# A change to a kernel

A Trainium2 kernel in Tile for eight cores. Each change is traced through the code before it is run; then its result is given, and at the end why.

## The inputs

From the reference program:

~~~python
D_MODEL = 1024
BATCH = 1
SEQ = 2048
DEPTH = 1
CHUNK = 64
WINDOW = 128
WINDOW_CHUNKS = WINDOW // CHUNK
N_Q_HEADS = 8
N_KV_HEADS = 2
Q_PER_KV = N_Q_HEADS // N_KV_HEADS
HEAD_DIM = 64
ATTN_WIDTH = N_Q_HEADS * HEAD_DIM
KV_WIDTH = N_KV_HEADS * HEAD_DIM
SSM_WIDTH = D_MODEL // 2
SSM_GROUP = 16
SSM_GROUPS = SSM_WIDTH // SSM_GROUP
SSM_STATE = 64
DT_MIN = 1e-3
DT_MAX = 1e-1
N_BRANCHES = 2
IN_WIDTH = ATTN_WIDTH + 2 * KV_WIDTH + SSM_WIDTH + N_BRANCHES * D_MODEL
D_FF = 2816
CONV_WIDTH = 3
REL_BUCKETS = 32
REL_MAX_DIST = 128
RMS_EPS = 1e-6
NEG_INF = -1e30
kernel_name = "hybrid_swa_sink_s5_convffn_block"
~~~

The reference program's inputs, by name, type and shape, before any split over the cores:

~~~text
x: bfloat16 [1, 2048, 1024]
w_in: bfloat16 [1, 1024, 3328]
attn_sinks: bfloat16 [1, 8]
w_attn_branch: bfloat16 [1, 512, 1024]
lam_re: bfloat16 [1, 32, 64]
lam_im: bfloat16 [1, 32, 64]
log_dt: bfloat16 [1, 32]
ssm_b_re: bfloat16 [1, 32, 64, 16]
ssm_b_im: bfloat16 [1, 32, 64, 16]
ssm_c_re: bfloat16 [1, 32, 16, 64]
ssm_c_im: bfloat16 [1, 32, 16, 64]
ssm_d: bfloat16 [1, 512]
w_glu: bfloat16 [1, 512, 512]
b_glu: bfloat16 [1, 512]
w_ssm_branch: bfloat16 [1, 512, 1024]
w_out: bfloat16 [1, 1024, 1024]
rel_bias: bfloat16 [32, 8]
norm_mix: bfloat16 [1, 1024]
norm_ffn: bfloat16 [1, 1024]
w_up: bfloat16 [1, 1024, 5632]
conv_w: bfloat16 [1, 3, 5632]
conv_b: bfloat16 [1, 5632]
w_down: bfloat16 [1, 2816, 1024]
norm_final: bfloat16 [1024]
~~~

## The kernel

This version passes the check below. Parts that the changes do not touch are left out, as marked.

~~~python
import math
import ml_dtypes
import numpy as np
import concourse.bass as bass
from concourse import mybir
from concourse import replica_groups as rgp
from concourse.libnrt import CoreAddress
ALL = ("core_a", "core_b", "hbm")
BF = mybir.dt.bfloat16
F32 = mybir.dt.float32
ALU = mybir.AluOpType
ACT = mybir.ActivationFunctionType
AX = mybir.AxisListType
ET = mybir.EngineType
D = 1024
KT = 8
TOK = 256
DFF = 2816
FT = 22
EPS = 1e-6
NEG = -1e30
T = 8
NCH = 256
GROUP = [list(range(8))]
def input_shard_spec():
    return {
        "x": (None, ALL, None),
        "lam_re": (None, ALL, None),
        "lam_im": (None, ALL, None),
        "log_dt": (None, ALL),
        "ssm_b_re": (None, ALL, None, None),
        "ssm_b_im": (None, ALL, None, None),
        "ssm_c_re": (None, ALL, None, None),
        "ssm_c_im": (None, ALL, None, None),
        "ssm_d": (None, ALL),
    }
def _t5_bucket(rel):
    nb, max_exact = 16, 8
    bucket = (rel > 0).astype(np.int32) * nb
    n = np.abs(rel)
    large = max_exact + (
        np.log(np.maximum(n, 1) / max_exact) / np.log(128 / max_exact) * (nb - max_exact)
    ).astype(np.int32)
    large = np.minimum(large, nb - 1)
    return bucket + np.where(n < max_exact, n, large)
def _bc(ap, axis, n):
    a = ap.unsqueeze(axis)
    shape = list(a.shape)
    shape[axis] = n
    return a.broadcast_to(shape)
def kernel(tc, ins, outs):
    nc = tc.nc
    out = outs[0]
    A = {k: ins[k][tuple(slice(None) for _ in ins[k].shape)] for k in ins}
    dve, act, pool_e, pe = nc.vector, nc.scalar, nc.gpsimd, nc.tensor
    bfn = ml_dtypes.bfloat16
    ident_t = nc.inline_tensor(np.eye(128, dtype=np.float32).astype(bfn), name="c_ident")
    ctab = np.zeros((128, NCH + 320), np.float32)
    ctab[:, 0:NCH] = np.arange(NCH)
    rel = np.arange(320) - 191
    ctab[_t5_bucket(rel), NCH + np.arange(320)] = 1.0
    ctab_t = nc.inline_tensor(ctab.astype(bfn), name="c_tab")
    ptab = np.zeros((8, 64, 3), np.float32)
    for r in range(1, 8):
        for p in range(2):
            ptab[r, (r - 1) * 2 + p, p] = 1.0
    ptab[0, :, 2] = NEG
    ptab_t = nc.inline_tensor(ptab.astype(bfn), name="c_ptab")
    bias_dram = nc.dram_tensor("bias_scratch", [64, 8, 320], BF)
    from contextlib import ExitStack
    with ExitStack() as es:
# ... lines 72 to 75 left out
        cur = [mixer.enter_context(tc.sbuf_pool(name="mk", bufs=2))]
        ps = es.enter_context(tc.psum_pool(name="ps", bufs=8))
        es.enter_context(nc.allow_non_contiguous_dma("small parameter loads"))
        def sb(name, shape, dt=F32):
            return cp.tile(shape, dt, name=name)
        def mb(name, shape, dt=F32):
            return mp.tile(shape, dt, name=name)
        def pst(shape, dt=F32, name="pt"):
            return ps.tile(shape, dt, name=name, tag="ps")
        def wk(shape, dt=F32, tag="wk", bufs=2):
            return cur[0].tile(shape, dt, name=tag, tag=tag, bufs=bufs)
        man = es.enter_context(ExitStack())
        man.enter_context(tc.manual_schedule(engines={ET.PE, ET.DVE, ET.Activation, ET.SP, ET.Pool}))
        NP = 9
        x_sb = sb("x_sb", [128, 2, D], BF)
        xv = A["x"][0].rearrange("(t p) d -> p t d", p=128)
        ident = sb("ident", [128, 128], BF)[:]
        iota = mb("iota", [128, NCH], BF)[:]
        onehot = mb("onehot", [32, 320], BF)[:]
        vec_n = mb("vec_n", [8, 128], BF)
        vec_m = mb("vec_m", [12, 128], BF)
        lam_re = mb("lam_re", [128, 2], BF)
        lam_im = mb("lam_im", [128, 2], BF)
        ldt = mb("ldt", [128, 2], BF)
        nc.scalar.dma_start(out=ident, in_=ident_t[:, :])
        nc.sync.dma_start(out=x_sb[:, 0, :], in_=xv[:, 0, :])
        nc.sync.dma_start(out=x_sb[:, 1, :], in_=xv[:, 1, :])
        nc.scalar.dma_start(out=vec_n[:], in_=A["norm_mix"].rearrange("o (k p) -> (o k) p", p=128))
        ldv = A["log_dt"][0:1, :].rearrange("o (a b) -> o b a", b=2)
        for b in range(2):
            nc.gpsimd.dma_start(
                out=ldt[64 * b : 64 * b + 64, :], in_=ldv[:, b, :].broadcast_to([64, 2])
            )
        relb = mb("relb", [32, 8], BF)
        nc.gpsimd.dma_start(out=relb[:], in_=A["rel_bias"][:, :])
        nc.gpsimd.dma_start(out=onehot, in_=ctab_t[0:32, NCH:])
        nc.gpsimd.dma_start(out=iota, in_=ctab_t[:, 0:NCH])
        mhalf = sb("mhalf", [128, 1])
        pool_e.memset(mhalf[:], -0.5)
        zz = mb("zz", [128, 512], BF)
        dve.memset(zz[:], 0.0)
        ones = sb("ones", [128, 128])
        dve.memset(ones[:], 1.0)
        pidv = dve.partition_id()
        prev = dve.snap((pidv + 7) % 8)
        warm = sb("warm", [128, 1])
        act.activation(warm[:], ones[:, 0:1], ACT.Exp)
        ss = mb("ss", [128, 4])
        dve.memset(ss[:], 0.0)
        gx = mb("gx", [128, 2, 2, T, 64], BF)
        dve.memset(gx[:], 0.0)
        ca = mb("ca", [128, 2, 2, NP, 64], BF)
        dve.memset(ca[:], 0.0)
        lall = mb("lall", [128, 8, 64], BF)
        dve.memset(lall[0:64, 0, :], 0.0)
        hst = mb("hst", [128, 2, 2, NCH + 1], BF)
        dve.memset(hst[:, :, :, 0:1], 0.0)
        qpi = mb("qpi", [128, 1])
        dve.memset(qpi[:], math.pi / 2)
        bias = mb("bias", [128, 2, 8, 128], BF)
        def wchunk(view, pool=None, **kw):
            w = (pool or wp).tile([128, 2048], BF, name="w", **(kw or dict(tag="w")))
            k = view.shape[1]
            nc.sync.dma_start(out=w[:].rearrange("p (k n) -> p k n", k=k), in_=view)
            return w[:].rearrange("p (k n) -> p k n", k=k)
        win_v = A["w_in"][0].rearrange("(k p) n -> p k n", p=128)
        def win_chunk(c):
            return wchunk(win_v[:, :, c * 256 : (c + 1) * 256])
        br = mb("br", [128, 2, 16], BF)
        bi = mb("bi", [128, 2, 16], BF)
        w_kv = win_chunk(2)
        w_u = [win_chunk(3), win_chunk(4)]
        nc.sync.dma_start(out=lam_re[:], in_=A["lam_re"][0].rearrange("(a b) p -> (b p) a", b=2))
        nc.sync.dma_start(out=lam_im[:], in_=A["lam_im"][0].rearrange("(a b) p -> (b p) a", b=2))
        nc.sync.dma_start(out=br[:], in_=A["ssm_b_re"][0].rearrange("(a b) p c -> (b p) a c", b=2))
        nc.sync.dma_start(out=bi[:], in_=A["ssm_b_im"][0].rearrange("(a b) p c -> (b p) a c", b=2))
        c2 = mb("c2", [64, 2, 2, 64], BF)
        for j, nm in enumerate(("ssm_c_re", "ssm_c_im")):
            v = A[nm][0].rearrange("g c p -> (g c) p")
            for dup in range(2):
                nc.sync.dma_start(out=c2[:, j, dup, :], in_=v)
        w_q = [wchunk(win_v[:, 4 * i : 4 * i + 4, 0:512]) for i in range(2)]
        w_g = [win_chunk(5)]
        dsk = mb("dsk", [64, 1], BF)
        nc.sync.dma_start(out=dsk[:], in_=A["ssm_d"].rearrange("o c -> c o"))
        w_g.append(win_chunk(6))
        sink_b = mb("sink_b", [128, 8], BF)
        nc.sync.dma_start(out=sink_b[:], in_=A["attn_sinks"][0:1, :].broadcast_to([128, 8]))
        nc.sync.dma_start(out=vec_m[0:8, :], in_=A["norm_ffn"].rearrange("o (k p) -> (o k) p", p=128))
        nc.sync.dma_start(out=vec_m[8:12, :], in_=A["b_glu"].rearrange("o (k p) -> (o k) p", p=128))
        cv_n = sb("cv_n", [44, 4, 128], BF)
        nc.sync.dma_start(out=cv_n[:, 0:3, :], in_=A["conv_w"][0].rearrange("j (k p) -> k j p", p=128))
        nc.sync.dma_start(out=cv_n[:, 3, :], in_=A["conv_b"].rearrange("o (k p) -> (o k) p", p=128))
        def rstd_of(ss, ss_b, name):
            r = sb(name, [128, 1])
            dve.tensor_scalar(r[:], ss, ss_b, D * EPS, ALU.add, ALU.add)
            pool_e.tensor_tensor(r[:], r[:], mhalf[:], ALU.pow)
            return r
        wz = pst([128, 512])
        def pe_warm(n):
            for _ in range(n):
                pe.matmul(wz[:], zz[:, 0:128], zz[:], start=True, stop=True)
        pe_warm(5)
        xps = [pst([128, 4, TOK], BF) for _ in range(2)]
        for t in range(2):
            for k in range(KT):
                pe.transpose(xps[k // 4][:, k % 4, t * 128 : (t + 1) * 128], x_sb[:, t, k * 128 : (k + 1) * 128], ident)
            if t == 0:
                vps = pst([128, 8], BF)
                pe.transpose(vps[:], vec_n[0:8, :], ident[0:8, 0:8])
        pe_warm(2)
        gmix = sb("gmix", [128, 8])
        dve.tensor_copy(gmix[:], vps[:])
        jn0 = wk([128, D], BF, "junk0", 1)
        jn1 = wk([128, D], BF, "junk1", 1)
        act.activation(jn0[:], x_sb[:, 0, :], ACT.Square, accum_out=ss[:, 0:1])
        act.activation(jn0[:, 0:512], x_sb[:, 1, 0:512], ACT.Square, accum_out=ss[:, 2:3])
        rs = [rstd_of(ss[:, 0:1], ss[:, 1:2], "rs0")]
        dve.scalar_tensor_tensor(
            jn1[:, 512:], x_sb[:, 1, 512:], 1.0, x_sb[:, 1, 512:], ALU.mult, ALU.mult, accum_out=ss[:, 3:4]
        )
        rs.append(rstd_of(ss[:, 2:3], ss[:, 3:4], "rs1"))
        TWO_PI = 6.283185
        MAGIC = 12582912.0
        dt = mb("dt", [128, 2])
        xh = mb("xh", [128, KT, TOK], BF)
        xl = wk([128, KT, TOK], BF, "a4", 1)
        xg = wk([128, KT * TOK], F32, "xg", 1)[:].rearrange("p (k t) -> p k t", k=KT)
        def x_hi(eng, k):
            src = xps[k // 4][:, k % 4, :]
            if eng is act:
                act.activation(xh[:, k, :], src, ACT.Copy, scale=gmix[:, k : k + 1])
            else:
                dve.tensor_scalar(xh[:, k, :], src, gmix[:, k : k + 1], None, ALU.mult)
        for k in (1, 3, 5, 6, 7):
            x_hi(act, k)
        for k in (0, 2):
            x_hi(dve, k)
        dg = wk([128, TOK], F32, "qf", 4)[:].rearrange("p (t n) -> p t n", t=2)
        for t in range(2):
            dve.tensor_scalar(dg[:, t, :], ident, rs[t][:], 32.0, ALU.mult, ALU.mult)
        x_hi(dve, 4)
        rs32 = [mb(f"rs32{t}", [128, 1]) for t in range(2)]
        rrow = mb("rrow", [128, TOK])
        hT = mb("hT", [128, KT, TOK], BF)
        k_ps = pst([128, TOK])
        rrow_p = pst([128, TOK])
        KO = (1, 0, 3, 2, 5, 6, 7, 4)
        def k_mm(lo, ks, first, last):
            for k in ks:
                pe.matmul(k_ps[:], w_kv[:, k, 0:128], (xh, xl)[lo][:, k, :], start=first == (lo, k), stop=last == (lo, k))
        k_mm(0, KO[:6], (0, 1), None)
        for t in range(2):
            pe.matmul(rrow_p[:, t * 128 : (t + 1) * 128], ones[:], dg[:, t, :], start=True, stop=True)
        k_mm(0, KO[6:], None, None)
        dve.tensor_copy(rrow[:], rrow_p[:])
        v_sb = mb("v_sb", [128, 4, 128], BF)
        v_ps = pst([128, 2, 128])
        for t in (1, 0):
            for k in KO:
                pe.matmul(
                    v_ps[:, t, :], xh[:, k, t * 128 : (t + 1) * 128], w_kv[:, k, 128:256],
                    start=k == KO[0], stop=k == KO[-1],
                )
        for k in range(KT):
            act.activation(xg[:, k, :], xps[k // 4][:, k % 4, :], ACT.Copy, scale=gmix[:, k : k + 1])
            pool_e.tensor_tensor(xl[:, k, :], xg[:, k, :], xh[:, k, :], ALU.subtract)
            dve.tensor_tensor(hT[:, k, :], xg[:, k, :], rrow[:], ALU.mult)
        for t in range(2):
            dve.tensor_scalar(rs32[t][:], rs[t][:], 32.0, None, ALU.mult)
        ups = []
        def u_mm(c):
            ups.extend(pst([128, TOK]) for _ in range(2))
            for k in range(KT):
                for m in (2 * c, 2 * c + 1):
                    pe.matmul(
                        ups[m][:], w_u[c][:, k, (m % 2) * 128 : (m % 2) * 128 + 128], hT[:, k, :],
                        start=k == 0, stop=k == KT - 1,
                    )
        u_mm(0)
        bp = pst([8, 320])
        pe.matmul(bp[:], relb[:], onehot, start=True, stop=True)
        u_mm(1)
        bv = mb("bv", [8, 320], BF)
        act.activation(bv[:], bp[:], ACT.Copy)
        nc.gpsimd.dma_start(out=bias_dram[:, :, :].rearrange("q h k -> h q k"), in_=_bc(bv[:], 1, 64))
        pid = nc.gpsimd.partition_id()
        ptab_s = sb("ptab_s", [64, 3], BF)
        nc.gpsimd.dma_start(out=ptab_s[:], in_=ptab_t[bass.ds(pid, 1), :, :].rearrange("o k n -> (o k) n"))
        act.activation(dt[:], ldt[:], ACT.Exp)
        xr = mb("xr", [128, 2])
        phi = mb("phi", [128, 2])
        lr = mb("lr", [128, 2])
        li = mb("li", [128, 2])
        t2 = mb("t2", [128, 2])
        t3 = mb("t3", [128, 2])
        dve.tensor_tensor(xr[:], lam_re[:], dt[:], ALU.mult)
        dve.scalar_tensor_tensor(phi[:], lam_im[:], 1.0 / (2.0 * math.pi), dt[:], ALU.mult, ALU.mult)
        kx = mb("kx", [128, 2, NP])
        kc = mb("kc", [128, 2, 2, NP])
        for a in range(2):
            dve.tensor_scalar(kx[:, a, :], iota[:, 0:NP], xr[:, a : a + 1], None, ALU.mult)
        dve.tensor_scalar(t2[:], phi[:], MAGIC, MAGIC, ALU.add, ALU.subtract)
        mag = mb("mag", [128, 2, NP])
        xm = mb("xm", [128, 2])
        dve.tensor_scalar(xm[:], xr[:], 1.0, None, ALU.min)
        dve.tensor_tensor(phi[:], phi[:], t2[:], ALU.subtract)
        th = mb("th", [128, 2])
        act.activation(mag[:], kx[:], ACT.Exp)
        act.activation(th[:], xm[:], ACT.Tanh, scale=0.5)
        dve.tensor_copy(lr[:], lam_re[:])
        dve.tensor_copy(li[:], lam_im[:])
        for a in range(2):
            dve.tensor_scalar(kc[:, 0, a, :], iota[:, 0:NP], phi[:, a : a + 1], None, ALU.mult)
        rk = mb("rk", [128, 2, NP])
        rot = mb("rot", [128, 2, 2, NCH])
        den = mb("den", [128, 2])
        dve.tensor_tensor(den[:], lr[:], lr[:], ALU.mult)
        dve.tensor_scalar(rk[:], kc[:, 0], MAGIC, MAGIC, ALU.add, ALU.subtract)
        dve.tensor_tensor(t2[:], li[:], li[:], ALU.mult)
        dve.tensor_tensor(kc[:, 0], kc[:, 0], rk[:], ALU.subtract)
        act.activation(kc[:, 1], kc[:, 0], ACT.Abs)
        sc_k = mb("sc_k", [128, 2, 2, NP])
        act.activation(sc_k[:, 0], kc[:, 0], ACT.Sin, scale=TWO_PI)
        act.activation(sc_k[:, 1], kc[:, 1], ACT.Sin, scale=-TWO_PI, bias=qpi[:])
        shf = mb("shf", [128, 2])
        act.activation(shf[:], phi[:], ACT.Sin, scale=TWO_PI / 2)
        dve.tensor_tensor(den[:], den[:], t2[:], ALU.add)
        rr = wk([128, 2, NCH], F32, "rw", 1)
        for a in range(2):
            dve.tensor_scalar(rot[:, 0, a, :], iota, kc[:, 0, a, 8:9], None, ALU.mult)
        dve.reciprocal(den[:], den[:])
        dve.tensor_scalar(rr[:], rot[:, 0], MAGIC, MAGIC, ALU.add, ALU.subtract)
        dve.tensor_tensor(rot[:, 0], rot[:, 0], rr[:], ALU.subtract)
        act.activation(rot[:, 1], rot[:, 0], ACT.Abs)
        ES, EC = rot[:, 0], rot[:, 1]
        u_send = wk([128, 1024], BF, "xsend", 1)[:].rearrange("p (r s c) -> p r s c", r=8, s=4)
        u_recv = mb("u_recv", [128, 8, 4, 32], BF)
        for m in (0, 2, 1, 3):
            for hf in range(2):
                src = ups[m][64 * hf : 64 * hf + 64, :].rearrange("p (c j s) -> p s j c", j=4, s=2)
                for s_ in range(2):
                    dst = u_send[64 * (1 - s_) : 64 * (1 - s_) + 64, 2 * m + hf]
                    if m % 2 == 1:
                        dve.tensor_copy(dst, src[:, s_])
                    else:
                        act.activation(dst, src[:, s_], ACT.Copy)
        tick = mb("tick", [1, 16], BF)
        nc.sync.dma_start(out=tick[:, 0:8], in_=u_send[0:1, 7, 3, 0:8])
        k_recv = mb("k_recv", [128, 8, 128], BF)
        v_recv = mb("v_recv", [64, 8, 128], BF)
        coll = ExitStack()
        cc = coll.enter_context(
            tc.collective(replica_groups=GROUP, shared_outs=[u_recv[:], k_recv[:], v_recv[:]], sems=2)
        )
        s_u, s_kv = cc.sems
        inc_u = cc.remote_dma_broadcast_einops(
            u_recv[:].rearrange("p r s c -> p r (s c)"),
            u_send.rearrange("p r s c -> p r (s c)"),
            remote_sem=s_u,
            rearrange="R p S f -> S p R f",
        )
        base = bias_dram[:, :, :]
        toep = bass.AP(base.tensor, 127, [[8 * 320 - 1, 64], [320, 8], [1, 128]])
        for h0 in (0, 64):
            nc.gpsimd.dma_start(out=bias[h0 : h0 + 64, 1], in_=toep)
        qT = mb("qT", [128, 2, 4, TOK], BF)
        w_qp = wk([128, 4096], BF, "a8", 1)[:].rearrange("p (k m kv d) -> p k m kv d", k=KT, m=4, kv=2)
        kk = mb("kk", [128, 2, 64 + TOK], BF)
        k_mm(1, range(KT), None, (1, KT - 1))
        kf = wk([128, TOK], F32, "qf", 4)
        dve.tensor_tensor(kf[:], k_ps[:], rrow[:], ALU.mult)
        act.activation(kk[:, 0, 64:], kf[:], ACT.Copy)
        for t in range(2):
            act.activation(v_sb[:, 2 * t + 1, :], v_ps[:, t, :], ACT.Copy, scale=rs32[t][:])
        act.activation(ES, ES, ACT.Sin, scale=TWO_PI)
        act.activation(EC, EC, ACT.Sin, scale=-TWO_PI, bias=qpi[:])
        cst = mb("cst", [128, 2, 2, 16])
        for ri in range(2):
            ctp = pst([128, 64], BF)
            pe.transpose(ctp[:], c2[:, ri].rearrange("p a b -> p (a b)"), ident[0:64, 0:64])
            for b in range(2):
                P = slice(64 * b, 64 * b + 64)
                act.activation(
                    cst[P, ri], ctp[P, :].rearrange("p (a b c) -> p b a c", a=2, b=2)[:, b], ACT.Copy,
                    scale=(1.0, -1.0)[ri],
                )
        def q_mm(m):
            p = pst([128, TOK])
            for j in range(2 * KT):
                k = j % KT
                src = (xh, xl)[j // KT]
                lw = w_qp[:, k, m].rearrange("p kv d -> p (kv d)")
                pe.matmul(p[:], lw, src[:, k, :], start=j == 0, stop=j == 2 * KT - 1)
            return p
        def q_out(m, p):
            qf = wk([128, TOK], F32, "qf", 4)
            dve.scalar_tensor_tensor(qf[:], p[:], 0.125, rrow[:], ALU.mult, ALU.mult)
            act.activation(qT[:, 0, m, :], qf[:], ACT.Copy)
            return qf
        def q_lo(m, qf):
            pool_e.tensor_tensor(qT[:, 1, m, :], qf[:], qT[:, 0, m, :], ALU.subtract)
        attnT = mb("attnT", [128, 4, TOK], BF)
        mx = mb("mx", [128, 2, 8])
# ... lines 380 to 383 left out
        def att_mm(t):
            lg = [pst([128, 4, 128]) for _ in range(2)]
            lgs[t] = lg
            for m in range(4):
                for n, (qi, ki) in enumerate(((0, 0), (1, 0), (0, 1))):
                    for c in range(2):
                        for kv in range(2):
                            R = slice(64 * kv, 64 * kv + 64)
# ... lines 392 to 396 left out
        def att_max(t):
            ls = wk([128, KT * TOK], F32, "xg", 1)[:, 0:1024] if t == 0 else wk([128, 1024], F32, "ls1", 1)[:]
            ls = ls.rearrange("p (h k) -> p h k", h=8)
            lg = lgs[t]
# ... lines 401 to 411 left out
        def att_exp(t, hs):
            pb, ls = pbs[t]
            for h_ in hs:
                act.activation(
                    pb[:, h_, :], ls[:, h_, :], ACT.Exp, bias=mx[:, t, h_ : h_ + 1],
                    accum_out=sm[:, t, h_ : h_ + 1],
                )
            if 7 in hs:
                act.activation(esk[:, t, :], esk[:, t, :], ACT.Exp)
        def att_norm(t):
            pb = pbs[t][0]
            dve.tensor_tensor(sm[:, t, :], sm[:, t, :], esk[:, t, :], ALU.add)
            dve.tensor_scalar(sm[:, t, :], sm[:, t, :], 0.5, None, ALU.mult)
            dve.reciprocal(sm[:, t, :], sm[:, t, :])
            for h_ in range(8):
                dve.tensor_scalar(pb[:, h_, :], pb[:, h_, :], sm[:, t, h_ : h_ + 1], None, ALU.mult)
        def att_tr(t):
            pb = pbs[t][0]
            p1 = pst([128, 8, 128], BF)
            for h_ in range(8):
                pe.transpose(p1[:, h_, :], pb[:, h_, :], ident)
            pt1 = wk([128, 8, 128], BF, "pt1", 2)
            dve.tensor_copy(pt1[:], p1[:])
            return pt1
        def att_out(t, pt1):
            o = pst([128, 4, 128])
            for kv in range(2):
                C = slice(64 * kv, 64 * kv + 64)
                for c in range(2):
                    for m in range(4):
                        pe.matmul(
                            o[C, m, 64 * c : 64 * c + 64], v_sb[:, 2 * t + c, C],
                            pt1[:, 4 * kv + m, 64 * c : 64 * c + 64], start=True, stop=True,
                        )
            dve.tensor_copy(attnT[:, :, t * 128 : (t + 1) * 128], o[:])
        gates = mb("gates", [128, 16, TOK], BF)
        def gate(m):
            p = pst([128, TOK])
            w = w_g[m // 2]
            for k in range(KT):
                pe.matmul(p[:], w[:, k, (m % 2) * 128 : (m % 2) * 128 + 128], hT[:, k, :], start=k == 0, stop=k == KT - 1)
            act.activation(gates[:, m, :], p[:], ACT.Tanh, scale=0.5)
        for m in range(4):
            gate(m)
        fills = []
        for i in range(2):
            for kv in range(2):
                fills.append(
                    lambda i=i, kv=kv: dve.tensor_copy(
                        w_qp[:, 4 * i : 4 * i + 4, :, kv, :],
                        w_q[i].rearrange("p k (kv m d) -> p kv k m d", kv=2, m=4)[:, kv],
                    )
                )
        v_send = mb("v_send", [64, 128], BF)
        k_send = mb("k_send", [128, 2, 64], BF)
        fills += [
            lambda: dve.tensor_tensor(kk[:, 1, 64:], kf[:], kk[:, 0, 64:], ALU.subtract),
            lambda: dve.tensor_copy(v_send[:], v_sb[64:128, 3, :]),
            lambda: dve.tensor_copy(k_send[:], kk[:, :, TOK:]),
# ... lines 471 to 474 left out
        def fill():
            if fills:
                fills.pop(0)()
# ... lines 478 to 484 left out
        fill()
        dve.scalar_tensor_tensor(e1[:], mag[:, :, 1], 1.0, em[:], ALU.subtract, ALU.subtract)
        fill()
        dve.scalar_tensor_tensor(e1[:], xr[:], 1.0, e1[:], ALU.is_gt, ALU.mult)
# ... lines 489 to 514 left out
        fill()
        dve.tensor_tensor(cf[:, 1], cf[:, 1], t3[:], ALU.subtract)
        fill()
        dve.tensor_tensor(cf[:, 0], cf[:, 0], den[:], ALU.mult)
# ... lines 519 to 529 left out
        )
        nc.sync.dma_start(out=tick[:, 8:16], in_=k_send[0:1, 1, 0:8])
        w_g += [win_chunk(8 + i) for i in range(-1, 5)]
        def rows_chunks(name, n_rows):
            v = A[name][0].rearrange("(k p) n -> p k n", p=128)
            return [wchunk(v[:, 2 * i : 2 * i + 2, :]) for i in range(n_rows // 256)]
        wab_v = A["w_attn_branch"][0].rearrange("(kv m d) n -> kv d m n", kv=2, d=64)
        w_ab = []
        for i in range(2):
            w = wp.tile([128, 2048], BF, name="w", tag="w")
            wv = w[:].rearrange("p (k n) -> p k n", k=2)
            for kv in range(2):
                nc.sync.dma_start(out=wv[64 * kv : 64 * kv + 64], in_=wab_v[kv][:, 2 * i : 2 * i + 2, :])
            w_ab.append(wv)
        w_glu = wchunk(A["w_glu"][0].rearrange("(k p) n -> p k n", p=128))
        w_sb = rows_chunks("w_ssm_branch", 512)
        w_o = rows_chunks("w_out", 1024)
        npi = mb("npi", [128, 2, NP])
        pool_e.tensor_scalar(npi[:], pw[:, 1], -1.0, None, ALU.mult)
        cc.wait_inc(s_u, inc_u, acquire=[u_recv[:]])
        cc.wait_inc(s_kv, inc_kv, acquire=[k_recv[:], v_recv[:]])
        coll.close()
        bb = mb("bb", [128, 2, 2, 16])
        tb = mb("tb", [128, 2, 2, 16])
        cre, cim = _bc(cf[:, 0], 2, 16), _bc(cf[:, 1], 2, 16)
        dve.tensor_tensor(bb[:, 0], br[:], cre, ALU.mult)
        dve.tensor_tensor(tb[:, 0], bi[:], cim, ALU.mult)
        dve.tensor_tensor(bb[:, 1], bi[:], cre, ALU.mult)
        dve.tensor_tensor(tb[:, 1], br[:], cim, ALU.mult)
        dve.tensor_tensor(bb[:, 0], bb[:, 0], tb[:, 0], ALU.subtract)
        dve.tensor_tensor(bb[:, 1], bb[:, 1], tb[:, 1], ALU.add)
        qfs = []
        def gx_mid():
            qfs.append(q_out(0, qps[0]))
        def cprod(eng, o, pre, pim, vre, vim, write, tag, mid=None):
            for ri, (a0, b0, a1, b1) in enumerate(((pre, vre, pim, vim), (pre, vim, pim, vre))):
# ... lines 566 to 569 left out
                for a in range(2):
                    eng.tensor_tensor(q0[:, a], a0[a], b0[a], ALU.mult)
                    eng.tensor_tensor(q1[:, a], a1[a], b1[a], ALU.mult)
                for a in range(2):
                    for b in range(2):
                        P = slice(64 * b, 64 * b + 64)
                        dst = write(ri, a, b)
                        if ri == 0:
                            eng.tensor_tensor(dst, q0[P, a], q1[P, a], ALU.subtract)
                        else:
                            eng.tensor_tensor(dst, q0[P, a], q1[P, a], ALU.add)
        cprod(
            dve,
            [128, 2, T, 16],
            [_bc(pw[:, 0, a, 0:T], 2, 16) for a in range(2)],
            [_bc(pw[:, 1, a, 0:T], 2, 16) for a in range(2)],
            [_bc(bb[:, 0, a], 1, T) for a in range(2)],
            [_bc(bb[:, 1, a], 1, T) for a in range(2)],
            lambda ri, a, b: gx[64 * b : 64 * b + 64, ri, a, :, 16 * (2 * a + b) : 16 * (2 * a + b) + 16],
            "cp",
# ... lines 590 to 594 left out
        for ri in range(2):
            for a in range(2):
# ... lines 597 to 599 left out
                if ri == 0:
                    dve.tensor_copy(wst[:, ri, a], tp[:])
                else:
                    act.activation(wst[:, ri, a], tp[:], ACT.Copy)
        hmask = mb("hmask", [64, 1])
        dve.tensor_copy(hmask[:], ptab_s[:, 2:3])
        dve.tensor_copy(bias[:, 0], bias[:, 1])
        dve.tensor_scalar(bias[0:64, 0, :, 0:64], bias[0:64, 0, :, 0:64], hmask[:], None, ALU.add)
        sink = mb("sink", [128, 8])
        dve.tensor_copy(sink[:], sink_b[:])
        dve.tensor_copy(
            kk[:, :, 0:64], k_recv[:, bass.ds(prev, 1), :].rearrange("p o (a b) -> p (o a) b", a=2)
        )
        dve.tensor_copy(v_sb[0:64, 0, :], v_recv[:, bass.ds(prev, 1), :].rearrange("p o f -> p (o f)"))
        def q_mid():
            for m in range(3):
                q_lo(m, qfs[m])
        cprod(
            pool_e,
            [128, 2, NP, 16],
            [_bc(pw[:, 0, a], 2, 16) for a in range(2)],
            [_bc(npi[:, a], 2, 16) for a in range(2)],
            [_bc(cst[:, 0, a], 1, NP) for a in range(2)],
            [_bc(cst[:, 1, a], 1, NP) for a in range(2)],
            lambda ri, a, b: ca[64 * b : 64 * b + 64, ri, a, :, 16 * (2 * a + b) : 16 * (2 * a + b) + 16],
            "cq",
# ... lines 626 to 628 left out
        for ri in range(2):
            p = pst([128, 2, NCH])
            for a in range(2):
                for j in range(4):
                    pe.matmul(p[:, a, :], wst[:, ri, a, 3 - j, :], u_recv[:, :, j, :], start=j == 0, stop=j == 3)
            sps.append(p)
        Sr, Si = sps[0][:], sps[1][:]
        qps.append(q_mm(3))
        wr = wk([128, 2, NCH], F32, "rw", 1)
        wi = mb("wi", [128, 2, NCH])
        tmp = mb("rtmp", [128, 2, NCH])
        tmp2 = mb("rtmp2", [128, 2, NCH])
        gr = mb("gr", [128, 2, NCH])
        gi = mb("gi", [128, 2, NCH])
        dve.tensor_tensor(wr[:], Sr, EC, ALU.mult)
        dve.tensor_tensor(tmp[:], Si, ES, ALU.mult)
        dve.tensor_tensor(wi[:], Si, EC, ALU.mult)
        dve.tensor_tensor(tmp2[:], Sr, ES, ALU.mult)
        pool_e.tensor_tensor(wi[:], wi[:], tmp2[:], ALU.subtract)
        dve.tensor_tensor(wr[:], wr[:], tmp[:], ALU.add)
        qf3 = q_out(3, qps[3])
        q_lo(3, qf3)
        vps = pst([128, 12], BF)
        pe.transpose(vps[:], vec_m[:], ident[0:12, 0:12])
        vecs = sb("vecs", [128, 12])
        act.activation(vecs[:, 0:8], vps[:, 0:8], ACT.Copy, scale=32.0)
        bgh = sb("bgh", [128, 4])
        act.activation(bgh[:], vps[:, 8:12], ACT.Copy, scale=0.5)
        cvp = pst([128, 4, 44], BF)
        for j in range(4):
            pe.transpose(cvp[:, j, :], cv_n[:, j, :], ident[0:44, 0:44])
        cv = sb("cv", [128, 4, 44])
        act.activation(cv[:], cvp[:], ACT.Copy)
        gate(4)
        gate(5)
        att_mm(0)
        att_mm(1)
        r8 = [mag[:, a, 8:9].broadcast_to([128, NCH]) for a in range(2)]
        for a in range(2):
            dve.tensor_tensor_scan(gr[:, a, :], r8[a], wr[:, a, :], 0.0, ALU.mult, ALU.add)
        for a in range(2):
            dve.tensor_tensor_scan(gi[:, a, :], r8[a], wi[:, a, :], 0.0, ALU.mult, ALU.add)
        pool_e.tensor_tensor(wi[:], gr[:], ES, ALU.mult)
        pool_e.tensor_tensor(wr[:], gi[:], EC, ALU.mult)
        gate(6)
        lp = pst([64, T * 64])
        n = 0
        for a in range(2):
            for ri in range(2):
                pe.matmul(lp[:], gx[:, ri, a, 0, :], ca[:, ri, a, 0:T, :].rearrange("p l c -> p (l c)"), start=n == 0, stop=n == 3)
                n += 1
        act.activation(lall[0:64, 2:8, :], lp[:, 64 : 7 * 64].rearrange("p (l c) -> p l c", c=64), ACT.Copy)
        act.activation(lall[64:128, 1:8, :], lp[:, 64:].rearrange("p (l c) -> p l c", c=64), ACT.Copy)
        att_max(0)
        gate(7)
# ... lines 684 to 697 left out
        dve.tensor_tensor(tmp2[:], gi[:], ES, ALU.mult)
        dve.tensor_tensor(hst[:, 0, :, 1:], tmp[:], tmp2[:], ALU.subtract)
        dve.tensor_tensor(hst[:, 1, :, 1:], wr[:], wi[:], ALU.add)
        att_norm(0)
        y_send = wk([128, 1024], BF, "xsend", 1)[:].rearrange("p (r c t) -> p r c t", r=8, c=32)
        y_recv = mb("y_recv", [128, 8, 32, 4], BF)
        ysv = y_send.rearrange("p r c t -> p (r c) t")
        for tau in range(4):
            p = pst([128, NCH])
            for j in range(tau + 1):
                d_ = tau - j
                pe.matmul(
                    p[:], lall[:, 2 * d_ : 2 * d_ + 2, :].rearrange("p l c -> p (l c)"), u_recv[:, :, j, :],
                    start=j == 0, stop=False,
                )
            for a in range(2):
                for ri in range(2):
                    pe.matmul(
                        p[:],
                        ca[:, ri, a, 2 * tau + 1 : 2 * tau + 3, :].rearrange("p l c -> p (l c)"),
                        hst[:, ri, a, 0:NCH],
                        start=False,
                        stop=a == 1 and ri == 1,
# ... lines 721 to 740 left out
        def ab(m):
            p = pst([128, TOK])
            for k in range(4):
                pe.matmul(p[:], w_ab[k // 2][:, k % 2, m * 128 : (m + 1) * 128], attnT[:, k, :], start=k == 0, stop=k == 3)
            dve.scalar_tensor_tensor(m1[:, m, :], gates[:, m, :], 1.0, p[:], ALU.add, ALU.mult)
# ... lines 746 to 750 left out
        for b in range(2):
            for q in range(2):
                o, i = y2v[64 * b : 64 * b + 64, q], yrv[64 * q : 64 * q + 64, b]
                if b == 0:
                    dve.tensor_copy(o, i)
                else:
                    act.activation(o, i, ACT.Copy)
        ab(4)
        ab(5)
        yb = mb("yb", [128, 4, TOK], BF)
        for m in range(4):
# ... lines 762 to 764 left out
            tg = wk([128, TOK], BF, "tg", 2)
            act.activation(tg[:], p[:], ACT.Tanh, scale=0.5, bias=bgh[:, m : m + 1])
            dve.scalar_tensor_tensor(yb[:, m, :], tg[:], 1.0, y2[:, m, :], ALU.add, ALU.mult)
        ab(6)
        ab(7)
        mixT = wk([128, KT, TOK], BF, "a4", 1)
        for m in range(8):
            p = pst([128, TOK])
# ... lines 773 to 776 left out
            dve.tensor_tensor(mixT[:, m, :], m1[:, m, :], m2[:], ALU.add)
        x2 = sb("x2", [128, 2, D])
        h2T = sb("h2T", [128, KT, TOK + 2], BF)
        hal_s = sb("hal_s", [16, D], BF)
        h2s = {}
        ss2 = mb("ss2", [128, 4])
        dve.memset(ss2[:], 0.0)
        def out_mm(t, hf, p=None, ks=range(KT)):
            S = slice(hf * 512, (hf + 1) * 512)
            if p is None:
                p = pst([128, 512])
            for k in ks:
                pe.matmul(
                    p[:], mixT[:, k, t * 128 : (t + 1) * 128], w_o[k // 2][:, k % 2, S],
                    start=k == 0, stop=k == KT - 1,
                )
            return p
        def out_x2(t, hf, p):
            S = slice(hf * 512, (hf + 1) * 512)
            dve.scalar_tensor_tensor(x2[:, t, S], p[:], 0.25, x_sb[:, t, S], ALU.mult, ALU.add)
            jn = wk([128, D], BF, f"junk{t}", 1)
            act.activation(jn[:, 0:512], x2[:, t, S], ACT.Square, accum_out=ss2[:, 2 * t + hf : 2 * t + hf + 1])
        def out_norm(t):
            r = rstd_of(ss2[:, 2 * t : 2 * t + 1], ss2[:, 2 * t + 1 : 2 * t + 2], f"rs2{t}")
            h2 = wk([128, D], BF, "h", 2)
            h2s[t] = h2
            act.activation(h2[:, 512:], x2[:, t, 512:], ACT.Copy, scale=r[:])
            dve.tensor_scalar(h2[:, 0:512], x2[:, t, 0:512], r[:], None, ALU.mult)
        def h2_tr(t):
            for hf in range(2):
                tp = pst([128, 4, 128], BF)
                for k in range(4):
                    kk_ = 4 * hf + k
                    pe.transpose(tp[:, k, :], h2s[t][:, kk_ * 128 : (kk_ + 1) * 128], ident)
                c = slice(2 + t * 128, 2 + (t + 1) * 128)
                if hf == 0:
                    for k in (0, 2):
                        dve.tensor_tensor(h2T[:, k : k + 2, c], tp[:, k : k + 2, :], _bc(vecs[:, k : k + 2], 2, 128), ALU.mult)
                else:
                    for k in range(4):
                        act.activation(h2T[:, 4 + k, c], tp[:, k, :], ACT.Copy, scale=vecs[:, 4 + k : 5 + k])
        for hf in range(2):
            out_x2(1, hf, out_mm(1, hf))
        out_norm(1)
        with tc.collective(replica_groups=GROUP, shared_outs=[hal_s[:]], sems=1) as cc:
# ... lines 822 to 827 left out
            h2_tr(1)
            out_mm(0, 1, op[1], range(5, KT))
            out_x2(0, 1, op[1])
            out_norm(0)
# ... lines 832 to 837 left out
        nfin = fp.tile([128, D], BF, name="nfin")
        w_up, w_dn = [], []
        for c in range(11):
            wv = wchunk(wup_v[:, :, c * 256 : (c + 1) * 256])
            wg = wchunk(wup_v[:, :, DFF + c * 256 : DFF + (c + 1) * 256])
            w_up.append((wv, wg))
            if c == 1:
                nc.sync.dma_start(out=nfin[:], in_=A["norm_final"].unsqueeze(0).broadcast_to([128, D]))
            if c > 1:
                w_dn.append(wchunk(wdn_v[:, 2 * c - 4 : 2 * c - 2, :], fp, tag=f"wd{c - 2}"))
        for c in (9, 10):
            w_dn.append(wchunk(wdn_v[:, 2 * c : 2 * c + 2, :], fp, tag=f"wd{c}"))
        gT = fp.tile([128, FT, TOK], BF, name="gT")
        def up_mm(p, i, side, c0, c1):
            w = w_up[i // 2][side]
            for k in range(KT):
                pe.matmul(
                    p[:, c0:c1], w[:, k, (i % 2) * 128 : (i % 2) * 128 + 128], h2T[:, k, c0:c1],
                    start=k == 0, stop=k == KT - 1,
                )
        ups = {}
        early = [(i // 2, i % 2) for i in range(6)]
        def early_mm(e):
            ups[e] = pst([128, TOK + 2])
            up_mm(ups[e], *e, 130, TOK + 2)
# ... lines 863 to 871 left out
        def flush():
            if pend:
                i, val, gt = pend.pop()
                gg = wk([128, TOK], BF, "gg", 3)
                act.activation(gg[:], gt[:], ACT.Gelu_apprx_tanh)
                pool_e.tensor_tensor(gT[:, i, :], gg[:], val[:], ALU.mult)
        o_recv = fp.tile([128, 8, D], BF, name="o_recv")
        o_h = [fp.tile([128, 512], BF, name=f"o_h{g}") for g in range(2)]
        o_rech = [fp.tile([64, 8, D], BF, name=f"o_rech{g}") for g in range(2)]
# ... lines 881 to 911 left out
        nf32 = fp.tile([128, D], BF, name="nf32")
        pool_e.tensor_scalar(nf32[:], nfin[:], 32.0, None, ALU.mult)
        nfs = fp.tile([128, 512], BF, name="nfs")
        x2s = [fp.tile([128, 512], F32, name=f"x2s{g}") for g in range(2)]
        for h in range(2):
            H, C = slice(64 * h, 64 * h + 64), slice(512 * h, 512 * h + 512)
# ... lines 918 to 920 left out
        both = fp.tile([128, 128], F32, name="both")
# ... lines 922 to 969 left out
        for n in range(2):
            S = slice(n * 512, (n + 1) * 512)
# ... lines 972 to 983 left out
        def finish_half(g, y3n, ssh, pieces):
            rsum = pst([128, 1])
            for j in range(pieces):
                pe.matmul(rsum[:], both[:], ssh[:, j : j + 1], start=j == 0, stop=j == pieces - 1)
            r = sb(f"rsh{g}", [128, 1])
            dve.tensor_scalar(r[:], rsum[:], D * EPS, None, ALU.add)
            pool_e.tensor_tensor(r[:], r[:], mhalf[:], ALU.pow)
            act.activation(o_h[g][:, 0:192], y3n[:, 0:192], ACT.Copy, scale=r[:])
            dve.tensor_scalar(o_h[g][:, 192:], y3n[:, 192:], r[:], None, ALU.mult)
            gather(1 + g)
        for g in range(2):
# ... lines 995 to 999 left out
            for n, (c0, c1) in enumerate(pieces):
# ... lines 1001 to 1009 left out
                S = slice(c0, c1)
# ... lines 1011 to 1016 left out
        for n, bs in enumerate(batches):
            for a, b in bs:
# ... lines 1019 to 1021 left out
                else:
                    if a == 1:
                        for h in range(2):
                            C = slice(512 * h, 512 * h + 512)
# ... lines 1026 to 1029 left out
~~~

## The check

Each version is built for the chip and then run in the instruction-level simulator with its race detector on. The run must end, and the outputs must be finite and agree with the reference within bounds. A version can fail by a data race, a semaphore race, a deadlock, NaN or inf, wrong values, a read of memory that it has not written, or a refusal by the build. The simulator fills memory that was never written with NaN and refuses most reads of bytes that still belong to an earlier tile. Tile gives a tile its slot at its first write; tiles of one tag take their slots in the order in which the code first writes them, while other ready work may be reordered; a deadlock over slots is found when the kernel is built. The race detector takes semaphore waits and drains, with what follows from them, as order. Queue order serves between TensorE's matmuls and transposes, except in the row-tile case below; on another engine it does not order a compute instruction's write after an earlier compute instruction's read, whatever the distance. It also counts as data races, when nothing orders them, two engines on one PSUM bank and 32-partition quadrant, reads included; two matmuls from different row tiles of one tiling mode into one bank and quadrant; and two Pool instructions in which different Q7 cores both read or both write the same 16 partitions, the cores being counted from each operand's start partition. A wait on an engine's compute instruction covers its earlier compute instructions. Most reads of SBUF or PSUM bytes last written under another tensor's name are refused, padding included.

## Change 1, to the kernel above

~~~diff
--- before.py
+++ after.py
@@ -106,12 +106,14 @@
             nc.gpsimd.dma_start(
                 out=ldt[64 * b : 64 * b + 64, :], in_=ldv[:, b, :].broadcast_to([64, 2])
             )
+        nc.gpsimd.dma_start(out=lam_re[:], in_=A["lam_re"][0].rearrange("(a b) p -> (b p) a", b=2))
+        nc.gpsimd.dma_start(out=lam_im[:], in_=A["lam_im"][0].rearrange("(a b) p -> (b p) a", b=2))
+        nc.gpsimd.dma_start(out=iota, in_=ctab_t[:, 0:NCH])
         relb = mb("relb", [32, 8], BF)
         nc.gpsimd.dma_start(out=relb[:], in_=A["rel_bias"][:, :])
         nc.gpsimd.dma_start(out=onehot, in_=ctab_t[0:32, NCH:])
-        nc.gpsimd.dma_start(out=iota, in_=ctab_t[:, 0:NCH])
         mhalf = sb("mhalf", [128, 1])
-        pool_e.memset(mhalf[:], -0.5)
+        dve.memset(mhalf[:], -0.5)
         zz = mb("zz", [128, 512], BF)
         dve.memset(zz[:], 0.0)
         ones = sb("ones", [128, 128])
@@ -145,8 +147,7 @@
         bi = mb("bi", [128, 2, 16], BF)
         w_kv = win_chunk(2)
         w_u = [win_chunk(3), win_chunk(4)]
-        nc.sync.dma_start(out=lam_re[:], in_=A["lam_re"][0].rearrange("(a b) p -> (b p) a", b=2))
-        nc.sync.dma_start(out=lam_im[:], in_=A["lam_im"][0].rearrange("(a b) p -> (b p) a", b=2))
+        w_q0 = wchunk(win_v[:, 0:4, 0:512])
         nc.sync.dma_start(out=br[:], in_=A["ssm_b_re"][0].rearrange("(a b) p c -> (b p) a c", b=2))
         nc.sync.dma_start(out=bi[:], in_=A["ssm_b_im"][0].rearrange("(a b) p c -> (b p) a c", b=2))
         c2 = mb("c2", [64, 2, 2, 64], BF)
@@ -154,7 +155,7 @@
             v = A[nm][0].rearrange("g c p -> (g c) p")
             for dup in range(2):
                 nc.sync.dma_start(out=c2[:, j, dup, :], in_=v)
-        w_q = [wchunk(win_v[:, 4 * i : 4 * i + 4, 0:512]) for i in range(2)]
+        w_q = [w_q0, wchunk(win_v[:, 4:8, 0:512])]
         w_g = [win_chunk(5)]
         dsk = mb("dsk", [64, 1], BF)
         nc.sync.dma_start(out=dsk[:], in_=A["ssm_d"].rearrange("o c -> c o"))
@@ -209,18 +210,18 @@
                 dve.tensor_scalar(xh[:, k, :], src, gmix[:, k : k + 1], None, ALU.mult)
         for k in (1, 3, 5, 6, 7):
             x_hi(act, k)
-        for k in (0, 2):
-            x_hi(dve, k)
+        x_hi(dve, 0)
         dg = wk([128, TOK], F32, "qf", 4)[:].rearrange("p (t n) -> p t n", t=2)
         for t in range(2):
             dve.tensor_scalar(dg[:, t, :], ident, rs[t][:], 32.0, ALU.mult, ALU.mult)
+        x_hi(dve, 2)
         x_hi(dve, 4)
         rs32 = [mb(f"rs32{t}", [128, 1]) for t in range(2)]
         rrow = mb("rrow", [128, TOK])
         hT = mb("hT", [128, KT, TOK], BF)
         k_ps = pst([128, TOK])
         rrow_p = pst([128, TOK])
-        KO = (1, 0, 3, 2, 5, 6, 7, 4)
+        KO = (1, 0, 3, 5, 2, 6, 7, 4)
         def k_mm(lo, ks, first, last):
             for k in ks:
                 pe.matmul(k_ps[:], w_kv[:, k, 0:128], (xh, xl)[lo][:, k, :], start=first == (lo, k), stop=last == (lo, k))
@@ -237,32 +238,46 @@
                     v_ps[:, t, :], xh[:, k, t * 128 : (t + 1) * 128], w_kv[:, k, 128:256],
                     start=k == KO[0], stop=k == KO[-1],
                 )
+        act.activation(dt[:], ldt[:], ACT.Exp)
+        def x_g(k):
+            act.activation(xg[:, k, :], xps[k // 4][:, k % 4, :], ACT.Copy, scale=gmix[:, k : k + 1])
+        def x_lo(k):
+            pool_e.tensor_tensor(xl[:, k, :], xg[:, k, :], xh[:, k, :], ALU.subtract)
+        def h_t(eng, k):
+            eng.tensor_tensor(hT[:, k, :], xg[:, k, :], rrow[:], ALU.mult)
         for k in range(KT):
-            act.activation(xg[:, k, :], xps[k // 4][:, k % 4, :], ACT.Copy, scale=gmix[:, k : k + 1])
-            pool_e.tensor_tensor(xl[:, k, :], xg[:, k, :], xh[:, k, :], ALU.subtract)
-            dve.tensor_tensor(hT[:, k, :], xg[:, k, :], rrow[:], ALU.mult)
-        for t in range(2):
-            dve.tensor_scalar(rs32[t][:], rs[t][:], 32.0, None, ALU.mult)
+            x_g(k)
+        for k in range(4):
+            x_lo(k)
+        h_t(pool_e, 6)
+        h_t(pool_e, 7)
+        for k in range(4, KT):
+            x_lo(k)
+        u_send = wk([128, 1024], BF, "xsend", 1)[:].rearrange("p (r s c) -> p r s c", r=8, s=4)
+        u_recv = mb("u_recv", [128, 8, 4, 32], BF)
         ups = []
         def u_mm(c):
             ups.extend(pst([128, TOK]) for _ in range(2))
-            for k in range(KT):
+            for k in KO if c == 0 else range(KT):
                 for m in (2 * c, 2 * c + 1):
                     pe.matmul(
-                        ups[m][:], w_u[c][:, k, (m % 2) * 128 : (m % 2) * 128 + 128], hT[:, k, :],
-                        start=k == 0, stop=k == KT - 1,
+                        ups[m][:], w_u[c][:, k, (m % 2) * 128 : (m % 2) * 128 + 128], (xh, hT)[c][:, k, :],
+                        start=k == (KO[0], 0)[c], stop=k == (KO[-1], KT - 1)[c],
                     )
+        def u_out(m):
+            for hf in range(2):
+                H = slice(64 * hf, 64 * hf + 64)
+                src = ups[m][H, :].rearrange("p (c j s) -> p s j c", j=4, s=2)
+                rsc = rrow[H, :].rearrange("p (c j s) -> p s j c", j=4, s=2)
+                for s_ in range(2):
+                    dst = u_send[64 * (1 - s_) : 64 * (1 - s_) + 64, 2 * m + hf]
+                    if m < 2:
+                        dve.tensor_tensor(dst, src[:, s_], rsc[:, s_], ALU.mult)
+                    else:
+                        act.activation(dst, src[:, s_], ACT.Copy)
         u_mm(0)
         bp = pst([8, 320])
         pe.matmul(bp[:], relb[:], onehot, start=True, stop=True)
-        u_mm(1)
-        bv = mb("bv", [8, 320], BF)
-        act.activation(bv[:], bp[:], ACT.Copy)
-        nc.gpsimd.dma_start(out=bias_dram[:, :, :].rearrange("q h k -> h q k"), in_=_bc(bv[:], 1, 64))
-        pid = nc.gpsimd.partition_id()
-        ptab_s = sb("ptab_s", [64, 3], BF)
-        nc.gpsimd.dma_start(out=ptab_s[:], in_=ptab_t[bass.ds(pid, 1), :, :].rearrange("o k n -> (o k) n"))
-        act.activation(dt[:], ldt[:], ACT.Exp)
         xr = mb("xr", [128, 2])
         phi = mb("phi", [128, 2])
         lr = mb("lr", [128, 2])
@@ -294,6 +309,11 @@
         dve.tensor_scalar(rk[:], kc[:, 0], MAGIC, MAGIC, ALU.add, ALU.subtract)
         dve.tensor_tensor(t2[:], li[:], li[:], ALU.mult)
         dve.tensor_tensor(kc[:, 0], kc[:, 0], rk[:], ALU.subtract)
+        for k in range(6):
+            h_t(dve, k)
+        u_mm(1)
+        bv = mb("bv", [8, 320], BF)
+        act.activation(bv[:], bp[:], ACT.Copy)
         act.activation(kc[:, 1], kc[:, 0], ACT.Abs)
         sc_k = mb("sc_k", [128, 2, 2, NP])
         act.activation(sc_k[:, 0], kc[:, 0], ACT.Sin, scale=TWO_PI)
@@ -301,6 +321,16 @@
         shf = mb("shf", [128, 2])
         act.activation(shf[:], phi[:], ACT.Sin, scale=TWO_PI / 2)
         dve.tensor_tensor(den[:], den[:], t2[:], ALU.add)
+        for t in range(2):
+            dve.tensor_scalar(rs32[t][:], rs[t][:], 32.0, None, ALU.mult)
+        u_out(0)
+        u_out(1)
+        u_out(2)
+        u_out(3)
+        nc.gpsimd.dma_start(out=bias_dram[:, :, :].rearrange("q h k -> h q k"), in_=_bc(bv[:], 1, 64))
+        pid = nc.gpsimd.partition_id()
+        ptab_s = sb("ptab_s", [64, 3], BF)
+        nc.gpsimd.dma_start(out=ptab_s[:], in_=ptab_t[bass.ds(pid, 1), :, :].rearrange("o k n -> (o k) n"))
         rr = wk([128, 2, NCH], F32, "rw", 1)
         for a in range(2):
             dve.tensor_scalar(rot[:, 0, a, :], iota, kc[:, 0, a, 8:9], None, ALU.mult)
@@ -309,17 +339,6 @@
         dve.tensor_tensor(rot[:, 0], rot[:, 0], rr[:], ALU.subtract)
         act.activation(rot[:, 1], rot[:, 0], ACT.Abs)
         ES, EC = rot[:, 0], rot[:, 1]
-        u_send = wk([128, 1024], BF, "xsend", 1)[:].rearrange("p (r s c) -> p r s c", r=8, s=4)
-        u_recv = mb("u_recv", [128, 8, 4, 32], BF)
-        for m in (0, 2, 1, 3):
-            for hf in range(2):
-                src = ups[m][64 * hf : 64 * hf + 64, :].rearrange("p (c j s) -> p s j c", j=4, s=2)
-                for s_ in range(2):
-                    dst = u_send[64 * (1 - s_) : 64 * (1 - s_) + 64, 2 * m + hf]
-                    if m % 2 == 1:
-                        dve.tensor_copy(dst, src[:, s_])
-                    else:
-                        act.activation(dst, src[:, s_], ACT.Copy)
         tick = mb("tick", [1, 16], BF)
         nc.sync.dma_start(out=tick[:, 0:8], in_=u_send[0:1, 7, 3, 0:8])
         k_recv = mb("k_recv", [128, 8, 128], BF)
~~~

### Trace

1. Hunks in order.
 - Loads: `lam_re`, `lam_im` move from the sync queue to gpsimd, and `iota` moves before `relb`. `mhalf` is memset by DVE instead of Pool.
 - Weights: `w_q0` is loaded right after `w_u`, tag "w".
 - `x_hi(dve, 2)` moves behind the two `dg` writes. `KO` becomes (1,0,3,5,2,6,7,4).
 - The `dt` Exp moves before the `xg` copies. The loop splits into `x_g`, `x_lo`, `h_t`; Pool makes `hT` 6 and 7, DVE 0 to 5. `u_send`, `u_recv` are named earlier.
 - `u_mm(0)` reads `xh` instead of `hT`. `u_out` multiplies m=0,1 by `rrow` on DVE and copies m=2,3 on ACT.
 - `u_mm(1)`, `bv`, the bias DMA, `ptab_s` and `rs32` move later. The old send loop is removed.

2. Parameter loads. Do the moved DMAs name tiles that exist? `lam_re`, `lam_im`, `iota` and `ldt` are all created above the first load. The views `"(a b) p -> (b p) a"` are unchanged. The Trainium skill ("DMA: Bandwidth & Descriptors") makes SWDGE the more flexible path, so nothing in a plain small load is barred from gpsimd. The first readers, `xr`, `phi`, `kx`, are DVE instructions later in the text, and Tile draws their waits. Closed.

3. `mhalf`. Its readers are the Pool `pow` instructions in `rstd_of` and `finish_half`. The writer `dve.memset(mhalf[:], -0.5)` precedes them and is now cross-engine, a tracked dependency on one SBUF tile. All 128 partitions of the [128,1] tile are written.

4. Tag "w". Old first-write order: w_kv, w_u0, w_u1, w_q0, w_q1, w_g0. New order: w_kv, w_u0, w_u1, w_q0, w_q1, w_g0, with the `br`, `bi`, `c2` loads falling between the two `w_q` loads. The slot sequence is identical. `w_q = [w_q0, wchunk(win_v[:, 4:8, 0:512])]` covers k 0..3 and 4..7, as `4*i : 4*i+4` did.

5. `KO`. All eight values 0..7 appear once. `k_mm(0, KO[:6], (0, 1), None)` starts at k=1, which is KO[0], and takes 1,0,3,5,2,6. `KO[6:]` is 7,4, without a start. The stop stays at (1,7). `v_ps` starts at k=1 and stops at k=4 for t=1 and then t=0. The t=0 start clears bits in the same bank, but the t=1 group is already finished and its data stays. The accumulation is intact.

6. Does `x_hi(dve, 2)` after `dg` make a cycle? `dg` needs `rs`, from ACT and DVE squares and Pool `pow`, all earlier. PE reads `xh` 2 fifth in `k_mm`, before the `rrow_p` matmuls that read `dg`. DVE does not wait on PE before `x_hi(dve, 2)`. No cycle. ACT and DVE both read the xps banks; bank-level tracking orders these reads in text order, and every edge points backwards.

7. `u_mm(0)` groups. For c=0, m=0 and 1: k runs 1,0,3,5,2,6,7,4, start at `(KO[0], 0)[0]`=1, stop at 4. The middle trip k=5 has neither flag. For c=1, m=2 and 3: k runs 0..7, start 0, stop 7. Each `ups[m]` is a [128,256] fp32 tile of 1024 bytes padded to a bank, so the interleaved m groups do not clear each other.

8. Are the values still right? The old result was W^T·(xg·rrow). `rrow` comes from ones·diag(32·rs), so `rrow[p,t]`=32·rs[t] on every partition. It varies by token only, the free axis of `ups`, so it factors out of the sum over k. `xh` is bf16(x·gmix), rounded once just as `hT` was. m=0,1 use `w_u[0]` with `xh` and get the multiply (`if m < 2`); m=2,3 use `hT` and are only copied. No double or missing scale.

9. `u_out` shapes. 256 = c 32 × j 4 × s 2, so `src[:, s_]` and `rsc[:, s_]` are [64,4,32], as is `u_send[64 rows, 2*m+hf]`. m=0 hf=0 writes row 0; m=1 hf=1 row 3; m=3 hf=1 row 7; both partition halves come from s_=0,1. All 8 rows are covered exactly once.

10. Operand legality of `dve.tensor_tensor(dst, src[:, s_], rsc[:, s_], ALU.mult)`. One input is PSUM, one SBUF; both start at partition 64·hf. The Trainium skill ("VectorE: DVE Perf Modes") puts the hang condition on two SBUF inputs in different quadrants, and here only `rrow` is in SBUF. The output starts at 0 or 64, a quadrant start in either case, and the removed loop's copies shifted partitions likewise. The Trainium skill's limit of one PSUM tensor input is kept.

11. Pool `h_t` 6 and 7. Inputs `xg` and `rrow` and output `hT` are SBUF, full 128 partitions, so each Q7 core keeps its own 16. DVE writes k 0..5 only, so bytes are disjoint. Does anyone read `hT` before its writers in text? `u_mm(1)` stands after `for k in range(6): h_t(dve, k)`, and both Pool calls are above it. `gate` is later.

12. PSUM slots. First-write order: wz, xps0, xps1 or vps, k_ps, rrow_p, v_ps, ups0: eight. (vps is first written before xps t=1 only; xps1 is written at k=4 of t=0, ahead of vps.) ups1 can take wz, idle after `pe_warm(2)`; bp can take vps, read by `gmix`; ups2 takes rrow_p's bank after the `rrow` copy; ups3 an xps bank after the `x_g` reads. Could `u_mm(1)` block ACT's `x_g`? No: all eight `x_g` are before it and need neither `ups2` nor `hT`. Live at that point: k_ps, v_ps, ups0..3, bp, seven banks. The next tile, ctp, has a free bank. `bv` frees bp soon after.

13. Engine queues. ACT: dt, x_g, mag, th, bv, Abs, Sin, u_out 2 and 3. `mag` needs `kx`, which DVE makes before its `h_t` block. DVE `h_t` needs `xg` and `rrow`, both earlier. Pool's bias DMA waits for `bv`, whose producer `bp` needs only `relb` and `onehot`. No backward wait appears.

14. Moved readers. `rs32` is written before the `v_sb` copies read it. `tick` reads `u_send[0:1, 7, 3, 0:8]`, written by ACT at m=3, hf=1, s_=1. The broadcast follows every `u_send` writer and needs both the DVE and ACT ones, tracked on the tile. Tag "xsend" still goes to u_send first, then y_send. The bias DRAM write still precedes the `toep` read. `ptab_s` is filled before `hmask`. Later `ups = {}` comes after the last `u_out` call.

15. Space: no tile is added or enlarged; only address order may shift, equally on all cores.

16. Weighing. No fault was found. The riskiest new access is the DVE multiply of a PSUM half by an `rrow` half into the other partition half of `u_send`; the common input start `H` and the token-only nature of `rrow` close it. The forecast is a pass.

Verdict before the run: it passes the check (chance of passing: 88 in 100).

### Result

The version passed the check.

## Why change 1 passed

A near version read memory that it had not written, or went out of bounds:

~~~text
concourse.bass_interp.WorkerFailure: Worker process crashed during simulation: 1 (exit code 1), 2 (exit code 1), 3 (exit code 1), 4 (exit code 1), 5 (exit code 1), 6 (exit code 1), 7 (exit code 1), 8 (exit code 1)
Worker 1 raised RuntimeError: Attempt to read data for sbuf tensor hT_246 (id: 53) accessed memory that's uninitialized
(The other workers' errors are in this exception's `raised`, and on stderr.)
~~~

From that version to this one:

~~~diff
--- before.py
+++ after.py
@@ -148,4 +148,5 @@
         w_kv = win_chunk(2)
         w_u = [win_chunk(3), win_chunk(4)]
+        w_q0 = wchunk(win_v[:, 0:4, 0:512])
         nc.sync.dma_start(out=br[:], in_=A["ssm_b_re"][0].rearrange("(a b) p c -> (b p) a c", b=2))
         nc.sync.dma_start(out=bi[:], in_=A["ssm_b_im"][0].rearrange("(a b) p c -> (b p) a c", b=2))
@@ -155,5 +156,5 @@
             for dup in range(2):
                 nc.sync.dma_start(out=c2[:, j, dup, :], in_=v)
-        w_q = [wchunk(win_v[:, 4 * i : 4 * i + 4, 0:512]) for i in range(2)]
+        w_q = [w_q0, wchunk(win_v[:, 4:8, 0:512])]
         w_g = [win_chunk(5)]
         dsk = mb("dsk", [64, 1], BF)
@@ -278,7 +279,4 @@
         bp = pst([8, 320])
         pe.matmul(bp[:], relb[:], onehot, start=True, stop=True)
-        u_mm(1)
-        bv = mb("bv", [8, 320], BF)
-        act.activation(bv[:], bp[:], ACT.Copy)
         xr = mb("xr", [128, 2])
         phi = mb("phi", [128, 2])
@@ -314,4 +312,7 @@
         for k in range(6):
             h_t(dve, k)
+        u_mm(1)
+        bv = mb("bv", [8, 320], BF)
+        act.activation(bv[:], bp[:], ACT.Copy)
         act.activation(kc[:, 1], kc[:, 0], ACT.Abs)
         sc_k = mb("sc_k", [128, 2, 2, NP])
~~~

The place most easily broken is where `hT` is written relative to `u_mm(1)`. The change splits the old loop: Pool makes slices 6 and 7 early, but slices 0 to 5 now come from `for k in range(6): h_t(dve, k)`, placed after the `kc` subtract. `u_mm(1)` is the first reader of `hT`, because `u_mm(0)` now takes `xh` through `(xh, hT)[c]`. In the passing version `u_mm(1)` stands directly after that loop, so all eight slices have a writer earlier in the code and Tile draws the waits.

The near version calls `u_mm(1)` directly after the `bp` matmul, above the DVE loop. Its k order starts at 0, so its first trip reads `hT[:, 0, :]`, which nothing has written. The message says that a read of `hT_246` "accessed memory that's uninitialized". It does not name the reader, but `u_mm(1)` is the only reader of `hT` that the near version places above a writer, and moving it (with `bv`) below the loop is the only edit of the repair that touches `hT`; the other splits the `w_q` loads. The rule comes from the code order and the message: a dependency on a write exists only if the write is traced before the read.

The other new dataflow also holds. `rrow` varies by token only, so multiplying `ups[0]` and `ups[1]` by it after the k sum replaces the scale inside `hT`, while `ups[2]` and `ups[3]` are only copied.

The trace in hindsight. The forecast was right. Step 11 decided it: it asked whether anyone reads `hT` before its writers and placed `u_mm(1)` after the six DVE calls and both Pool calls. That is exactly what the near version breaks, though step 16 named the `rrow` multiply as the riskiest access instead.

One sentence of step 6 is false: DVE does wait on PE before `x_hi(dve, 2)`, since the `gmix` copy reads the transpose in `vps` and `x_hi(dve, 0)` reads the transposes in `xps`. Those transposes stand above `k_mm` and need nothing from `x_hi(dve, 2)`, so its finding of no cycle holds. Step 12 rested partly on a guess: `wz` counted as idle after `pe_warm(2)` assumes that no left-out line uses it again. Step 15's remark on addresses equal across cores was also unshown. The pass settles for the checker the open doubts on PSUM slots, the mixed PSUM and SBUF multiply and its partition shift; it settles nothing about the chip.

To carry over. When a loop that produced a whole tile is split between engines and part of it moves down, check for each slice that its write still stands above the first reader in the code, and recheck which reader is now first.
